# A change to a kernel

A Trainium2 kernel in raw Bass. Each change is traced through the code before it is run; then its result is given, and at the end why.

## The inputs

From the reference program:

~~~python
D_MODEL = 1024
BATCH = 1
SEQ = 256
DEPTH = 2
HEAD_DIM = 64
N_SB_HEADS = 12
SB_WIDTH = N_SB_HEADS * HEAD_DIM
N_MEM_HEADS = 4
MEM_WIDTH = N_MEM_HEADS * HEAD_DIM
MEM_TOKENS = 256
MIX_WIDTH = SB_WIDTH + MEM_WIDTH
POOL_WINDOWS = (2, 4, 8, 16)
N_POOL_GROUPS = len(POOL_WINDOWS)
POOL_WIDTH = SB_WIDTH
POOL_GROUP = POOL_WIDTH // N_POOL_GROUPS
D_FF = -(-8 * D_MODEL // (3 * 256)) * 256
SB_BLOCK = 128
N_A_LAYERS = DEPTH // 2
N_B_LAYERS = DEPTH - N_A_LAYERS
EPS = 1e-6
DEPTH_2 = 1
N_HEADS_A = 8
N_IDX_HEADS = 8
IDX_DIM = 32
TOPK_TOKENS = 256
N_HEADS_B = 8
N_KV_GROUPS_B = 2
HEADS_PER_GROUP = N_HEADS_B // N_KV_GROUPS_B
CMP_BLOCK = 32
CMP_STRIDE = 16
CMP_HIDDEN = 128
SLC_BLOCK = 64
N_SLC_BLOCKS = 16
WINDOW = 512
FORCED_SCORE = 1.0e4
N_BUCKETS = 32
MAX_DISTANCE = 128
D_FF_2 = 4 * D_MODEL
Q_BLOCK_A = 128
Q_BLOCK_B = 64
W_QA = N_HEADS_A * HEAD_DIM
W_KA = HEAD_DIM
W_VA = HEAD_DIM
W_QI = N_IDX_HEADS * IDX_DIM
W_KI = IDX_DIM
W_WI = N_IDX_HEADS
def setup_inputs(seed=0):
    out = dict(first_inputs(seed))
    for name, value in second_inputs(seed + 1).items():
        if name != "x":
            out[name + "_2"] = value
    return out
def setup_inputs(seed=0):
    import zlib
    import numpy as np
    out = dict(_drawn_inputs(seed))
    spreads = {}
    factors = {'mem_norm': 8.0,
     'kv_norm': 2.841,
     'b_norm_mix': 4.897,
     'norm_mix_2': 3.283,
     'cmp_pe_k_2': 8.0,
     'cmp_pe_v_2': 3.078,
     'norm_mlp_2': 3.141,
     'norm_final_2': 2.727}
    for name, (base, spread) in spreads.items():
        noise = np.random.default_rng([zlib.crc32(name.encode()), seed]).standard_normal(out[name].shape)
        drawn = base * np.exp(spread * noise) if base else spread * noise
        out[name] = __import__('jax').numpy.asarray(drawn.astype(out[name].dtype))
    for name, factor in factors.items():
        out[name] = (out[name] * factor).astype(out[name].dtype)
    return out
~~~

## The kernel

This version passes the check below. Parts that the changes do not touch are left out, as marked.

~~~python
from contextlib import ExitStack
import numpy as np
import concourse.bass as bass
from concourse import mybir
S = 256
D = 1024
P = 128
KC = D // P
FF1 = 2816
FF2 = 4096
SB = 768
HD = 64
UNIT = 2048
# ... lines 14 to 26 left out
U0, G0, EMPTIED_BY, PAIR = {}, {}, [], []
_u = 0
for _n, _c, _g, _e in JOBS:
    U0[_n], G0[_n] = _u, len(EMPTIED_BY)
# ... lines 31 to 34 left out
def emptied(g, engine):
    return EMPTIED_BY[:g + 1].count(engine)
# ... lines 37 to 39 left out
NGROW = 8 * len(GAMMAS) + SB // P
# ... lines 41 to 44 left out
A0 = {"mem_a": 0, "mem_b": 4, "nsa": 8, "dsa": 24}
O0 = {"mem_a": 0, "sb": 2, "mem_b": 8, "nsa": 10, "dsa": 14}
def build(nc, A):
# ... lines 48 to 50 left out
    with ctx:
        def sem(name):
            return ctx.enter_context(nc.semaphore(name))
        first = (nc.sbuf_base + 31) // 32 * 32
        plan = {"at": 0}
        def place(name, cols, dt=fp32, at=None):
            if at is None:
                at = plan["at"]
# ... lines 59 to 64 left out
        a_hi = place("a_hi", KC * S, f32r)
        a_lo = place("a_lo", KC * S, f32r)
        m_hi = place("m_hi", KC * S, f32r)
        m_lo = place("m_lo", KC * S, f32r)
        ident = place("ident", P)
        ident_r = place("ident_r", P, f32r)
        gam = place("gam", NGROW + 2)
# ... lines 72 to 77 left out
        kvm = place("kvm", 2 * 2 * 512)
# ... lines 79 to 99 left out
        projA = over("projA", 2 * D)
        memx = over("memx", 2 * D)
        qTA = over("qTA", 512)
        mkTA = over("mkTA", 512)
        poolT = over("poolT", 8 * S)
        poolM = over("poolM", 2 * 4 * S)
        wgrp = over("wgrp", 8 * 192)
        stage = over("stage", 512 + 16)
        gamrow = over("gamrow", P)
        relb = over("relb", 16)
        onehot = over("onehot", 512)
# ... lines 111 to 128 left out
        ps = ctx.enter_context(nc.psum_tensor("ps", [P, 8, 512], fp32))
        L0, TB, OB = 4, 6, 2
        s_raw = [sem(f"raw_loaded{i}") for i in range(NRAW)]
        s_hi, s_lo, s_mm = sem("hi_split"), sem("lo_split"), sem("unit_multiplied")
        s_gact, s_gdve = sem("groups_emptied_act"), sem("groups_emptied_dve")
        s_x, s_mem, s_cst, s_pin, s_out = (sem(n) for n in ("x_loaded", "mem_loaded", "consts_loaded",
                                                                  "pool_loaded", "out_stored"))
        s_tabp, s_tab, s_tabd, s_strip = sem("table_product"), sem("table_copied"), sem("table_stored"), sem("strips_loaded")
# ... lines 137 to 139 left out
        s_dve, s_act = sem("dve_chain"), sem("act_chain")
        s_gfin, s_tin, s_sbc = sem("final_gamma_loaded"), sem("table_inputs_loaded"), sem("sb_consts_loaded")
        s_pool, s_poolc, s_grp = sem("pooled"), sem("pooled_copied"), sem("grouped")
        s_ghi, s_glo = sem("grouped_hi"), sem("grouped_lo")
        s_qk, s_qkc = sem("qk_transposed"), sem("qk_copied")
        s_lg, s_m, s_e, s_p = sem("logits"), sem("row_max"), sem("exps"), sem("probs")
        s_pt, s_ptc, s_pv = sem("probs_transposed"), sem("probsT_copied"), sem("values_mixed")
        s_ohi, s_olo = sem("pair_hi"), sem("pair_lo")
        s_z, s_abs, s_sbe, s_sbl, s_tri, s_wt, s_sbpv = (sem(n) for n in ("sb_scores", "sb_negated", "sb_log1p",
            "sb_softplus", "sb_summed", "sb_weights", "sb_mixed"))
        s_neg, s_qkd, s_ptd = sem("sb_mask_rounded"), sem("qk_copied_dve"), sem("probsT_copied_dve")
# ... lines 151 to 166 left out
        def tok(t, cols, T):
            return t[:, T * cols:(T + 1) * cols]
        def ch(t, c, n=1):
            return t[:, c * S:(c + n) * S]
        def chT(t, c, T):
            return t[:, c * S + T * P:c * S + (T + 1) * P]
        def bank(b, lo=0, hi=512):
            return ps[:, b, lo:hi]
        def pair_banks(q, lo=0, hi=512):
            return ps[:, 2 * q:2 * q + 2, lo:hi]
# ... lines 177 to 182 left out
        memP = {"mem_a": memPA, "mem_b": memPB}
        m_max, m_sum, m_rec = ([tiny[:, 184 + 8 * k + 2 * h:186 + 8 * k + 2 * h] for h in range(4)] for k in range(3))
# ... lines 185 to 198 left out
        x2h, x2l = m_hi[:, 0:960], m_lo[:, 0:960]
        pc_v = pc[:, :].rearrange("p (h n) -> p h n", h=16)[:, :, 0:15]
        def prob_of(p, e, lo, hi):
            return prob[:, 768 * (p % 2) + 384 * e + lo:768 * (p % 2) + 384 * e + hi]
        def probT_of(p, e):
            return (pb, pt)[p % 2][:, 384 * e:384 * e + 384]
        def mem_probs(stage, h, lo=0, hi=512):
            return memP[stage][:, 512 * h + lo:512 * h + hi]
        def mem_probsT(h, lo=0, hi=512):
# ... lines 208 to 213 stand in the diff
        def _(sp):
            sp.dma_start(ident[:, :], A["ident"]).then_inc(s_cst, 16)
            sp.dma_start(gamrow[0:NGROW, :], A["gamma_rows"]).then_inc(s_cst, 16)
            sp.dma_start(x_sb[:, :].rearrange("p (t d) -> p t d", t=2),
                         A["x"].rearrange("(t p) d -> p t d", p=P)).then_inc(s_x, 16)
            def load(us, i, src, n=UNIT):
                if not (isinstance(i, int) and us + 4 * i < NRAW):
                    sp.wait_ge(s_mm, 4 * i + us - NRAW + 1)
                sp.dma_start(ring(raw, us)[:, 0:n], src).then_inc(s_raw[us % NRAW], 16)
            def job(name, lo=0, hi=None):
                for j in range(lo, hi or dict((n, c) for n, c, _, _ in JOBS)[name]):
# ... lines 225 to 230 left out
            sp.dma_start(memx[:, :].rearrange("p (t d) -> p t d", t=2),
                         A["mem"].rearrange("(t p) d -> p t d", p=P)).then_inc(s_mem, 16)
            job("in", 2, 4)
            sp.dma_start(poolM[:, :], A["pool"]).then_inc(s_pin, 16)
            sp.dma_start(wgrp[0:96, :].rearrange("p (c n) -> p c n", c=8),
                         A["a_w_group"].rearrange("g (c p) n -> p (g c) n", p=96)).then_inc(s_pin, 16)
            sp.dma_start(relb[0:32, :], A["rel_bias_2"]).then_inc(s_tin, 16)
            sp.dma_start(onehot[0:33, :], A["onehot"]).then_inc(s_tin, 16)
            for name in ("mem_a", "mem_b", "a_out"):
# ... lines 240 to 254 left out
            for T in range(2):
                sp.wait_ge(s_fin, T + 2)
                sp.dma_start(A["out"][T * P:(T + 1) * P, :], tok(xn, D, T)).then_inc(s_out, 16)
            sp.wait_ge(s_out, 32)
        @block.gpsimd
        def _(pool):
            pool.wait_ge(s_tab, 1)
            pool.dma_start(A["table"], stage[0:16, 0:512]).then_inc(s_tabd, 16)
            pool.wait_ge(s_mm, U0["b_down"] + 1)
            pool.dma_start(gfin[:, :], A["final_norm"].partition_broadcast(P)).then_inc(s_gfin, 16)
            pool.wait_ge(s_mm, U0["b_down"] + 11)
# ... lines 266 to 269 left out
            for n, kv in enumerate(("k", "v")):
                pool.dma_start(per[16 * n:16 * n + 16, :], A[f"cmp_pe_{kv}_2"].rearrange("(j r) d -> j (r d)", r=2))\
                    .then_inc(s_ind, 16)
                pool.dma_start(w2[:, HD * n:HD * n + HD], A[f"cmp_w2_{kv}_2"]).then_inc(s_ind, 16)
            pool.wait_ge(s_mm, U0["down2"] + 1)
            pool.dma_start(gfin[:, :], A["norm_final_2"].partition_broadcast(P)).then_inc(s_gfin, 16)
        @block.scalar
        def _(act):
            A_ = nc.scalar.activation
# ... lines 279 to 283 left out
            def split_hi(us, i=0, n=UNIT):
                act.wait_ge(s_raw[us % NRAW], 16 * (us // NRAW + 1) + 16 * i)
                if not (isinstance(i, int) and us + 4 * i < NRAW):
                    act.wait_ge(s_mm, 4 * i + us - NRAW + 1)
                A_(ring(w_hi, us)[:, 0:n], ring(raw, us)[:, 0:n], ACT.Copy).then_inc(s_hi, 1)
            def split_job(name, n):
                for j in range(n):
                    split_hi(U0[name] + j)
            def squares(name, src, nb):
                for T in range(2):
                    ins = A_(tok(xn, D, T)[:, 512 * nb:512 * nb + 512], tok(src, D, T)[:, 512 * nb:512 * nb + 512],
# ... lines 295 to 297 left out
            def transposed_hi(k, dsts, banks):
                for r in banks:
                    act.wait_ge(s_tp, 4 * k + r + 1)
                    for j in range(2):
                        for g, hi in dsts:
                            c = 2 * r + j
                            src = bank(4 + r, S * j, S * j + S)
                            if g is None:
                                ins = A_(ch(hi, c), src, ACT.Copy)
                            else:
                                ins = A_(ch(hi, c), src, ACT.Copy, scale=gam[:, g + c:g + c + 1])
                    ins.then_inc(s_nhi, 1)
            def enter_norm(norm, prev, set_, dsts, following):
                split_hi(U0[following])
                split_hi(U0[following] + 1)
                transposed_hi(SET[set_], dsts, (0, 1))
                act.wait_ge(s_gdve, emptied(G0[prev], "dve"))
                squares(norm, x_sb, 0)
                transposed_hi(SET[set_], dsts, (2, 3))
                split_hi(U0[following] + 2)
                act.wait_ge(s_gdve, emptied(G0[prev] + 1, "dve"))
                squares(norm, x_sb, 1)
# ... lines 320 to 337 stand in the diff
            A_(gam[:, 0:NGROW], bank(0, 0, NGROW), ACT.Copy).then_inc(s_gam, 1)
            act.wait_ge(s_gam, 1)
            def presplit(name):
                for j in range(2):
                    split_hi(U0[name] + j)
            def rest(name, n):
                for j in range(2, n):
                    split_hi(U0[name] + j)
            def empty_group(g, view, norm, func=ACT.Copy, hi=512):
                act.wait_ge(s_rst, NORM["mix2" if norm == "front" else norm] + 1)
                for T in range(2):
                    ins = A_(view[:, T], bank(2 * PAIR[g] + T, 0, hi), func, scale=rst[norm][:, T:T + 1])
                ins.then_inc(s_gact, 1)
            def both(t, cols, lo, n=512):
                return t[:, 0:2 * cols].rearrange("p (t n) -> p t n", t=2)[:, :, lo:lo + n]
            k_x, k_m = SET["a_mix"], SET["mem"]
            to_a, to_m = [(GCOL["a_norm_mix"], a_hi)], [(GCOL["mem_norm"], m_hi)]
            transposed_hi(k_x, to_a, range(3))
            split_hi(U0["in"])
            transposed_hi(k_x, to_a, (3,))
            split_hi(U0["in"] + 1)
# ... lines 359 to 362 left out
            split_hi(U0["in"] + 2)
            transposed_hi(k_m, to_m, (1,))
            split_hi(U0["in"] + 3)
            transposed_hi(k_m, to_m, (2,))
            split_hi(U0["mem_a"])
            transposed_hi(k_m, to_m, (3,))
            def empty_wide(name, dst, units, norm, then):
                act.wait_ge(s_mm, U0[name] + units)
                empty_group(G0[name], both(dst, D, 0), norm)
                split_hi(then)
                empty_group(G0[name] + 1, both(dst, D, 512), norm)
            empty_wide("in", projA, 4, "a_mix", U0["mem_a"] + 1)
            act.wait_ge(s_mem, 16)
            act.wait_ge(s_rst, 1)
            squares("mem", memx, 0)
            squares("mem", memx, 1)
            presplit("mem_b")
            act.wait_ge(s_mm, U0["mem_a"] + 2)
            empty_group(G0["mem_a"], both(kvm[:, 0:1024], 512, 0), "mem")
# ... lines 382 to 408 stand in the diff
                def body(bs, i, last=False, final=False, entry=False):
                    b_of = bs + 2 * i
                    if not last:
                        for q in range(1 if entry else 0, 1 if final else 2):
                            split_hi(U0[name] + 2 * bs + 2 + q, i)
                        if entry:
                            act.wait_ge(s_rst, NORM[norm] + 1)
                        act.wait_ge(s_mm, U0[name] + 2 * bs + 2 + 4 * i)
                        if not isinstance(b_of, int) or b_of >= 2:
                            act.wait_ge(s_gdve, emptied(G0[name] - 1, "dve") + b_of - 1)
                        for T in range(2):
                            g0 = 1024 * (bs % 2) + 256 * T
                            ins = A_(mlp_a[:, g0:g0 + 256], bank(2 * PAIR[G0[name] + bs] + T, 0, 256), ACT.Sigmoid,
                                     scale=rst[norm][:, T:T + 1])
                        ins.then_inc(s_sg, 1)
                        if final:
                            split_hi(U0[name] + 2 * bs + 3)
                    if last or not isinstance(b_of, int) or b_of >= 1:
                        b = bs - 1
                        act.wait_ge(s_ht, done + b + 1 + 2 * i)
                        A_(h_hi[:, bass.ds(512 * b + 1024 * i, 512)], bank(4 + b % 2), ACT.Copy).then_inc(s_hhi, 1)
# ... lines 430 to 436 left out
            enter_norm("a_ffn", "a_out", "a_ffn", [(GCOL["a_norm_ffn"], a_hi)], "a_gu")
# ... lines 438 to 440 left out
            for j in range(2, 10):
                split_hi(U0["a_down"] + j)
            split_hi(U0["a_down"] + 10)
            enter_norm("b_mix", "a_down", "b_mix", [(GCOL["kv_norm"], a_hi), (GCOL["b_norm_mix"], m_hi)], "kv")
            for b in range(3):
# ... lines 446 to 449 left out
                act.wait_ge(s_mm, U0["kv"] + 2 * b + 2)
# ... lines 451 to 462 left out
            A_(sb_neg_r[:, :], sb_neg, ACT.Copy).then_inc(s_neg, 1)
            q_copy(6, ch(qTB, 0, 2), 4, HD ** -0.5)
            act.wait_ge(s_mm, U0["q"] + 4)
            empty_group(G0["q"] + 1, both(qB, D, 512), "b_mix")
            def sb_softplus(p):
                powered = []
                for e in range(2):
# ... lines 470 to 472 left out
                    A_(v, v, ACT.Exp).then_inc(s_act, 1)
                    powered.append(chain[0])
                for e in range(2):
                    act.wait_ge(s_act, powered[e])
                    v = sb_half(sbE, p, e)
                    A_(v, v, ACT.Ln, bias=1.0).then_inc(s_sbe, 1)
            def sb_weights(p):
# ... lines 480 to 482 left out
                A_(sbW[:, 768 * (p % 2):768 * (p % 2) + 768].rearrange("p (z n) -> p z n", z=2),
                   ps[:, SB_BANK[p % 3]:SB_BANK[p % 3] + 2, 0:384], ACT.Exp).then_inc(s_wt, 1)
# ... lines 485 to 492 left out
            mem_exps("mem_b", 0)
            sb_weights(5)
            mem_exps("mem_b", 1)
            sb_hi(4)
            mem_exps("mem_b", 2)
            mem_copy("mem_b", 0)
            sb_hi(5)
            mem_exps("mem_b", 3)
# ... lines 501 to 513 left out
            for b in range(5):
                us = U0["front"] + 2 * b + 2
# ... lines 516 to 523 left out
                act.wait_ge(s_mm, min(us, U0["cmp"]))
                n = 512 if b < 4 else 192
                empty_group(G0["front"] + b, both(front, W_FRONT, 512 * b, n), "front", hi=n)
            act.wait_ge(s_gact, emptied(G0["front_rest"], "act"))
            A_(gb.rearrange("p (t n) -> p t n", t=2), both(front, W_FRONT, C_GB, 24), ACT.Sigmoid).then_inc(s_gb, 1)
            act.preload_act_table(ACT.Exp)
            act.wait_ge(s_peT, 1)
            A_(peT, bank(6, 0, 32), ACT.Copy).then_inc(s_pec, 1)
            act.wait_ge(s_x2p, 1)
            A_(x2h, pb[:, 0:960], ACT.Copy).then_inc(s_x2h, 1)
# ... lines 534 to 536 left out
            def index_relu(h):
# ... lines 538 to 540 left out
                A_(pt[:, 512 * (h % 2):512 * (h % 2) + 512], bank(L0 + h % 2), ACT.Relu).then_inc(s_rl, 1)
# ... lines 542 to 544 left out
            A_(gth, ga2, ACT.Tanh).then_inc(s_tanh, 1)
# ... lines 546 to 549 left out
            A_(vcmp, bank(7, 0, 128), ACT.Copy).then_inc(s_cmpc, 1)
            for h in range(4, 8):
                index_relu(h)
            def gate_block(b):
                act.wait_ge(s_mm, U0["gates"] + 2 * b + 2)
                empty_group(G0["gates"] + b, both(gates, 2 * D, 512 * b), "front")
            act.wait_ge(s_clm, 1)
            A_(pc_v, pc_v, ACT.Exp).then_inc(s_cex, 1)
            split_hi(U0["gates"] + 2)
            act.wait_ge(s_cpt, 1)
            A_(pct[:, :], bank(7), ACT.Copy).then_inc(s_cptc, 1)
            gate_block(0)
            n, a0 = len(CAUSAL_PAIRS), A0["nsa"]
            for p in range(n + 3):
                if 2 <= p < n + 2:
                    act.wait_ge(s_pv, a0 + 2 * p - 6)
                    for e in range(2):
                        act.wait_ge(s_pt, a0 + 2 * p - 3 + e)
                        A_(probT_of(p - 2, e), bank(TB + e, 0, 384), ACT.Copy).then_inc(s_ptc, 1)
                if p < n:
                    for e in range(2):
# ... lines 571 to 576 left out
                        ins.then_inc(s_e, 1)
# ... lines 578 to 583 left out
            act.wait_ge(s_gact, emptied(G0["gates"] + 3, "act"))
            for n in range(2):
                v = both(gates, 2 * D, D * n, D)
                A_(v, v, ACT.Sigmoid).then_inc(s_sig, 1)
# ... lines 588 to 594 left out
            def up2(bs, i, last=False, final=False, entry=False):
                b_of = bs + 2 * i
                if not last:
# ... lines 598 to 601 left out
                    act.wait_ge(s_mm, U0["up2"] + 2 * bs + 2 + 4 * i)
                    if not isinstance(b_of, int) or b_of >= 2:
                        act.wait_ge(s_hb, b_of - 1)
                    for T in range(2):
                        r0 = 1024 * (bs % 2) + 512 * T
                        ins = A_(mlp_a[:, r0:r0 + 512], bank(2 * PAIR[G0["up2"] + bs] + T), ACT.Relu,
                                 scale=rst["mlp2"][:, T:T + 1])
                    ins.then_inc(s_gact, 1)
# ... lines 610 to 626 left out
            for nb in range(2):
                act.wait_ge(s_gdve, emptied(G0["down2"] + nb, "dve"))
                squares("final2", x_sb, nb)
        @block.vector
        def _(dve):
            V = nc.vector
            chain = [0]
            def link(ins):
                chain[0] += 1
                ins.then_inc(s_dve, 1)
                dve.wait_ge(s_dve, chain[0])
            def split_lo(us, i=0, n=UNIT):
                dve.wait_ge(s_hi, us + 1 + 4 * i)
                V.tensor_tensor(ring(w_lo, us)[:, 0:n], ring(raw, us)[:, 0:n],
                                ring(w_hi, us)[:, 0:n].bitcast(fp32), ALU.subtract).then_inc(s_lo, 1)
            def presplit(name):
                for j in range(2):
                    split_lo(U0[name] + j)
# ... lines 645 to 647 left out
            def inverse_rms(name):
# ... lines 649 to 654 left out
                for step in range(3):
                    link(V.tensor_tensor(t1, y, y, ALU.mult))
                    link(V.scalar_tensor_tensor(t1, t1, -0.5, var, ALU.mult, ALU.mult))
                    ins = V.scalar_tensor_tensor(y, t1, 1.5, y, ALU.add, ALU.mult)
# ... lines 659 to 661 left out
            def transposed_lo(k, dsts, banks):
                for r in banks:
                    dve.wait_ge(s_nhi, 4 * k + r + 1)
                    for j in range(2):
                        for g, hi, lo in dsts:
                            c = 2 * r + j
                            src, h = bank(4 + r, S * j, S * j + S), ch(hi, c).bitcast(fp32)
                            if g is None:
                                ins = V.tensor_tensor(ch(lo, c), src, h, ALU.subtract)
                            else:
                                ins = V.scalar_tensor_tensor(ch(lo, c), src, gam[:, g + c:g + c + 1], h,
                                                             ALU.mult, ALU.subtract)
                    ins.then_inc(s_nlo, 1)
            def half_done(name, nb, units):
                if nb == 0:
                    dve.wait_ge(s_half, HALF[name] + 1)
                else:
                    dve.wait_ge(s_mm, U0[name] + units)
            def add_to_x(name, units, nb):
                half_done(name, nb, units)
                v = x_sb[:, :].rearrange("p (t n) -> p t n", t=2)[:, :, 512 * nb:512 * nb + 512]
                V.tensor_tensor(v, v, pair_banks(PAIR[G0[name] + nb]), ALU.add).then_inc(s_gdve, 1)
            def enter_norm(norm, prev, units, set_, dsts, following):
                split_lo(U0[following])
                add_to_x(prev, units, 0)
                transposed_lo(SET[set_], dsts, (0,))
                add_to_x(prev, units, 1)
                transposed_lo(SET[set_], dsts, (1,))
                split_lo(U0[following] + 1)
# ... lines 691 to 700 stand in the diff
                ins.then_inc(s_dve, 1)
# ... lines 702 to 708 stand in the diff
                link(V.reciprocal(m_rec[h], m_sum[h]))
                for T in range(2):
                    v = mem_probs(stage, h, S * T, S * T + S)
                    ins = V.tensor_scalar(v, v, m_rec[h][:, T:T + 1], None, ALU.mult)
# ... lines 713 to 721 stand in the diff
            link(V.memset(pc[:, :], 0.0))
            dve.wait_ge(s_gam, 1)
            g1, g2 = GCOL["norm_mix_2"], GCOL["final_norm"]
            V.tensor_tensor(gam[:, g1:g1 + 8], gam[:, g1:g1 + 8], gam[:, g2:g2 + 8], ALU.mult).then_inc(s_dve, 1)
            chain[0] += 1
            k_x, k_m = SET["a_mix"], SET["mem"]
            to_a, to_m = [(GCOL["a_norm_mix"], a_hi, a_lo)], [(GCOL["mem_norm"], m_hi, m_lo)]
            transposed_lo(k_x, to_a, range(3))
            split_lo(U0["in"])
# ... lines 731 to 733 left out
            transposed_lo(k_m, to_m, (0,))
            split_lo(U0["in"] + 2)
            transposed_lo(k_m, to_m, (1,))
            split_lo(U0["in"] + 3)
            transposed_lo(k_m, to_m, (2,))
            split_lo(U0["mem_a"])
            transposed_lo(k_m, to_m, (3,))
            split_lo(U0["mem_a"] + 1)
# ... lines 742 to 762 stand in the diff
            def gated_dve(name, done, norm):
                def body(bs, i, last=False, final=False, entry=False):
                    b_of = bs + 2 * i
                    if not last:
                        for q in range(1 if entry else 0, 1 if final else 2):
                            split_lo(U0[name] + 2 * bs + 2 + q, i)
                        dve.wait_ge(s_sg, done + b_of + 1)
                        q = PAIR[G0[name] + bs]
                        g, h = (t[:, 1024 * (bs % 2):1024 * (bs % 2) + 512] for t in (mlp_a, mlp_b))
                        def times(dst, lo, sem_):
# ... lines 773 to 776 left out
                            ins.then_inc(sem_, 1)
# ... lines 778 to 808 left out
            def q_copy(k, dst, b):
                dve.wait_ge(s_qk, k + 1)
                V.tensor_scalar(dst, bank(b), HD ** -0.5, None, ALU.mult).then_inc(s_qkd, 1)
# ... lines 812 to 818 left out
            def sb_plus(p):
                for e in range(2):
# ... lines 821 to 823 left out
                    V.scalar_tensor_tensor(sb_half(sbL, p, e), bank(SB_BANK[p % 3] + e, 0, 384), 0.0,
                                           sb_half(sbE, p, e), ALU.max, ALU.add).then_inc(s_sbl, 1)
# ... lines 826 to 858 left out
            def final_rows(name, dst, load_no, sem_):
# ... lines 860 to 891 left out
            dve.wait_ge(s_mm, U0["cmp"] + 2)
# ... lines 893 to 922 left out
            for T in range(2):
                for odd in range(2):
                    v = pc[:, 256 * T:256 * T + 256].rearrange("p (h z n) -> p h z n", h=4, z=2)[:, :, odd, 0:15]
                    at = (8 + odd) * 384 + 224 + 128 * T
# ... lines 927 to 949 left out
            def top_taken(found):
                dve.wait_ge(s_dve, found)
# ... lines 952 to 954 left out
            for p in range(n + 3):
# ... lines 956 to 968 left out
                for k in range(TOP_STEPS.get(p, 0)):
                    if replaced:
                        dve.wait_ge(s_dve, replaced)
# ... lines 972 to 978 left out
                if p < n:
                    inverted = []
                    for e in range(2):
                        dve.wait_ge(s_e, a0 + 2 * p + e + 1)
                        inverted.append(marked(V.reciprocal(rrec[e], rsum[e])))
                    for e in range(2):
                        dve.wait_ge(s_dve, inverted[e])
# ... lines 986 to 997 left out
                if p == max(TOP_STEPS):
                    dve.wait_ge(s_dve, replaced)
# ... lines 1000 to 1004 left out
            dve.wait_ge(s_mm, U0["branch_a"] + 2)
            dve.wait_ge(s_sig, 1)
            for nb in range(2):
                v = gv[:, :, 512 * nb:512 * nb + 512]
                V.tensor_tensor(v, v, pair_banks(PAIR[G0["branch_a"] + nb]), ALU.mult).then_inc(s_gdve, 1)
# ... lines 1010 to 1012 left out
            for nb in range(2):
# ... lines 1014 to 1016 left out
                V.tensor_tensor(vb, vb, pair_banks(PAIR[G0["branch_b"] + nb]), ALU.mult).then_inc(s_gdve, 1)
                dve.wait_ge(s_gdve, emptied(G0["branch_b"] + nb, "dve"))
                V.tensor_tensor(va, va, vb, ALU.add).then_inc(s_mx, 1)
# ... lines 1020 to 1024 left out
            def up2(bs, i, last=False, final=False, entry=False):
                b_of = bs + 2 * i
                if not last:
                    for q in range(1 if entry else 0, 1 if final else 2):
                        split_lo(U0["up2"] + 2 * bs + 2 + q, i)
                    dve.wait_ge(s_gact, emptied(G0["up2"] - 1, "act") + b_of + 1)
# ... lines 1031 to 1057 left out
        def _(pe):
            MM = nc.tensor.matmul
            def group_free(g):
                before = [h for h in range(g) if PAIR[h] == PAIR[g]]
                if before:
                    e = EMPTIED_BY[before[-1]]
                    pe.wait_ge(s_gact if e == "act" else s_gdve, emptied(before[-1], e))
            def mult_pieces(us, pieces, parts, first, last, before=None, need=None):
                wp = [ring(t, us) for t in (w_hi, w_lo)]
                for n, (c, b, wd, off) in enumerate(pieces):
                    if before and n in before:
                        before[n]()
                    if need:
                        need(c)
                    for pn, (ap_, wp_) in enumerate(PASSES):
                        for T in range(2):
                            ins = MM(ps[:, b + T, 0:wd], chT(parts[ap_], c, T), wp[wp_][:, off:off + wd],
                                     start=(c == first and pn == 0), stop=(c == last and pn == 2))
                return ins
            def block_unit(us, i, q, g, parts, wd=512, nk=4, before=None, need=None):
                pe.wait_ge(s_lo, us + 1 + 4 * i)
                mult_pieces(us, [(nk * q + k, 2 * PAIR[g], wd, wd * k) for k in range(nk)], parts, 0, KC - 1,
                            before, need).then_inc(s_mm, 1)
            def wide_job(name, n, parts, c0=0, before=None, need=None, tail=None, between=None):
# ... lines 1082 to 1088 left out
                if between:
                    pe.wait_ge(s_lo, U0[name] + 1)
# ... lines 1091 to 1093 left out
                    columns(0, 1).then_inc(s_mm, 1)
# ... lines 1095 to 1102 left out
                for j in range(first_j, last_j):
                    us = U0[name] + j
                    pe.wait_ge(s_lo, us + 1)
# ... lines 1106 to 1110 left out
                    if j == n - 1 and name in HALF:
# ... lines 1112 to 1115 left out
                        columns(j, 1, (1,)).then_inc(s_mm, 1)
                    else:
                        mult_pieces(us, pieces, parts, *lim, before=calls, need=need)\
                            .then_inc(s_mm, 1)
                if last_j < n:
                    pe.wait_ge(s_lo, U0[name] + n - 1)
                    columns(n - 2, 0)
                    columns(n - 2, 1, (0,))
                    pe.wait_ge(s_lo, U0[name] + n)
                    columns(n - 1, 0).then_inc(s_half, 1)
                    columns(n - 2, 1, (1,)).then_inc(s_mm, 1)
# ... lines 1127 to 1129 left out
                    columns(n - 1, 1, (1,)).then_inc(s_mm, 1)
            def block_job(name, n, parts, before=None, need=None):
                for b in range(n):
                    group_free(G0[name] + b)
                    for q in range(2):
                        block_unit(U0[name] + 2 * b + q, 0, q, G0[name] + b, parts,
                                   before=before if b + q == 0 else None, need=need if b == 0 else None)
            def normed(set_):
                seen = set()
                def need(c):
# ... lines 1140 to 1151 left out
            def x_flips(prev, nb):
                def call():
                    pe.wait_ge(s_gdve, emptied(G0[prev] + nb, "dve"))
                    flips(lambda T: tok(x_sb, D, T), (2 * nb, 2 * nb + 1))
                return call
            MH, AH, HH = (m_hi, m_lo), (a_hi, a_lo), (h_hi, h_lo)
# ... lines 1158 to 1160 left out
            flips(lambda T: tok(x_sb, D, T), range(4))
            pe.wait_ge(s_gam, 1)
            def mem_flip(r):
                def call():
                    pe.wait_ge(s_mem, 16)
                    pe.wait_ge(s_nlo, 4 * SET["a_mix"] + r + 1)
                    flips(lambda T: tok(memx, D, T), (r,))
                return call
            wide_job("in", 4, AH, before={r: {3: mem_flip(r)} for r in range(4)}, need=normed("a_mix"))
            block_job("mem_a", 1, MH, need=normed("mem"))
            pe.wait_ge(s_pin, 32)
            pe.wait_ge(s_gact, emptied(G0["in"] + 1, "act"))
            for r in range(4):
                for c in (2 * r, 2 * r + 1):
                    o = S * (c % 2)
                    for T in range(2):
                        m0 = 1024 * T + S * (c // 2)
# ... lines 1178 to 1190 stand in the diff
                    n = min(P * c + P, 192 * g + 192) - at
# ... lines 1192 to 1198 stand in the diff
            def two_chunks(b, src):
                for c in range(2):
                    for T in range(2):
                        ins = nc.tensor.transpose(bank(b, S * c + P * T, S * c + P * T + P), src(c, T), ident[:, :])
# ... lines 1203 to 1224 stand in the diff
                    for M in range(2):
# ... lines 1226 to 1232 stand in the diff
                o = O0[stage] + p
                if o >= 2:
                    pe.wait_ge(s_olo, o - 1)
                pe.wait_ge(s_ptc, A0[stage] // 2 + p + 1)
                pe.wait_ge(s_ptd, A0[stage] // 2 + p + 1)
# ... lines 1238 to 1258 stand in the diff
                    b_of = bs + 2 * i
                    if isinstance(b_of, int):
                        group_free(G0[name] + bs)
                    else:
                        pe.wait_ge(s_gdve, emptied(G0[name] - 1, "dve") + b_of - 1)
                    start = isinstance(b_of, int) and bs == 0
                    for q in range(2):
                        block_unit(U0[name] + 2 * bs + q, i, q, G0[name] + bs, AH,
                                   before={2: x_flips(prev, 1)} if start and q == 0 else None,
                                   need=need if start else None)
                def flip(bs, i, bound=False):
                    b_of = bs + 2 * i
                    pe.wait_ge(s_gdve, emptied(G0[name] - 1, "dve") + b_of + 1)
# ... lines 1272 to 1291 left out
            a_last_flip = gated_pe("a_gu", 0, "a_ffn", "a_out")
# ... lines 1293 to 1298 left out
            def b_round(r, after):
                def call():
                    pe.wait_ge(s_gact, after)
# ... lines 1302 to 1337 left out
            def sb_values(p):
                o = O0["sb"] + p
                pe.wait_ge(s_wt, p + 1)
                pe.wait_ge(s_olo, o - 1)
                outs = [ps[64 * e:64 * e + 64, OB + o % 2, 0:S] for e in range(2)]
                for e in range(2):
                    v0 = SB + HD * (2 * p + e)
                    MM(outs[e], tok(kvB, 2 * SB, 0)[:, v0:v0 + HD], sb_half(sbW, p, e, 0, 256), start=True, stop=False)
                for e in range(2):
                    v0 = SB + HD * (2 * p + e)
# ... lines 1348 to 1376 left out
            pe.wait_ge(s_olo, O0["nsa"])
# ... lines 1378 to 1383 left out
            pe.wait_ge(s_gact, emptied(G0["front_rest"], "act"))
# ... lines 1385 to 1396 left out
            for r in range(8):
# ... lines 1398 to 1410 left out
                else:
                    c0 = (C_KS, C_KW)[r - 6]
                    flip64(b, 0, c0)
                    flip64(b, S, c0 + HD).then_inc(s_qk, 1)
            pe.wait_ge(s_x2, 1)
            pe.wait_ge(s_qkc, 15)
            for n in range(2):
                us = U0["cmp"] + n
                pe.wait_ge(s_lo, us + 1)
# ... lines 1420 to 1425 left out
                ins.then_inc(s_mm, 1)
# ... lines 1427 to 1466 left out
            def gate_piece(n):
                u, k = 2 + n // 4, n % 4
                us, g = U0["gates"] + u, G0["gates"] + u // 2
                if n % 8 == 0:
                    group_free(g)
                if k == 0:
                    pe.wait_ge(s_lo, us + 1)
                ins = mult_pieces(us, [(4 * (u % 2) + k, 2 * PAIR[g], 512, 512 * k)], AH, 0, KC - 1)
                if k == 3:
                    ins.then_inc(s_mm, 1)
# ... lines 1477 to 1494 left out
            def pair_transposes(p):
                pe.wait_ge(s_ptc, a0 + 2 * p - 4)
# ... lines 1497 to 1502 left out
            def pair_values(p):
                u = CAUSAL_PAIRS[p]
                o, v = u["out"], [tok(front, W_FRONT, T)[:, u["v"]:u["v"] + HD] for T in range(2)]
                pe.wait_ge(s_ptc, a0 + 2 * p - 2)
                if u["first"]:
                    pe.wait_ge(s_olo, o - 1)
# ... lines 1509 to 1517 left out
                for e in range(2):
                    MM(outs[e][:, P:S], v[1], probT_of(p, e)[:, S:S + P], start=False, stop=u["last"])\
                        .then_inc(s_pv, 1)
# ... lines 1521 to 1536 left out
            pe.wait_ge(s_olo, O0["dsa"] + 4)
# ... lines 1538 to 1543 left out
            wide_job("branch_b", 2, MH, c0=4, tail=mix_flips(0))
            wide_job("out2", 4, AH, before={0: {2: mix_flips(1)}}, need=normed("branches"), tail=x_flips("out2", 0))
            up_need = normed("mlp2")
            def up_mult(bs, i):
                b_of = bs + 2 * i
                if isinstance(b_of, int):
                    group_free(G0["up2"] + bs)
                else:
                    pe.wait_ge(s_gact, emptied(G0["up2"] - 1, "act") + b_of - 1)
                start = isinstance(b_of, int) and bs == 0
                for q in range(2):
                    block_unit(U0["up2"] + 2 * bs + q, i, q, G0["up2"] + bs, AH,
                               before={2: x_flips("out2", 1)} if start and q == 0 else None,
                               need=up_need if start else None)
# ... lines 1558 to 1567 left out
                ins.then_inc(s_ht, 1)
            up_mult(0, 0)
            up_mult(1, 0)
            up_flip(0, 0)
            with pe.Fori(0, 3) as i:
                up_mult(2, i)
                up_flip(1, i)
                up_mult(3, i)
                up_flip(2, i)
# ... lines 1577 to 1583 stand in the diff
    for h, branches in enumerate(heads):
        for n, b in enumerate(branches):
            end = h % 2 == 1 and n == len(branches) - 1
            out.append({"bias": None, "sel": False, "gate": None, "cmp": False, "head": h, "first": n == 0,
                        "last": n == len(branches) - 1, "pair": (o0 + h // 2, h % 2 == 0 and n == 0),
                        "end": (o0 + h // 2, chunk0 + h // 2) if end else None, **b})
    return out
KEYS = ((0, 128), (256, 512))
CAUSAL_PAIRS = []
for _h in range(0, 8, 2):
    _out = O0["nsa"] + _h // 2
    CAUSAL_PAIRS += [
        {"head": _h, "bias": 8 + _h, "gate": 8 + _h, "sel": False, "cmp": True, "q": 4, "k": 12 + _h // 4,
         "v": C_VS + HD * (_h // 4), "out": _out, "first": True, "last": False, "end": None},
        {"head": _h, "bias": 8 + _h, "gate": 16 + _h, "sel": False, "cmp": False, "q": 4, "k": 14 + _h // 4,
         "v": C_VW + HD * (_h // 4), "out": _out, "first": False, "last": True, "end": (_out, 4 + _h // 2)}]
for _h in range(0, 8, 2):
    _out = O0["dsa"] + _h // 2
    CAUSAL_PAIRS.append({"head": _h, "bias": _h, "gate": None, "sel": True, "cmp": False, "q": 0, "k": 10, "v": C_VA,
                         "out": _out, "first": True, "last": True, "end": (_out, _h // 2)})
# ... lines 1604 to 1607 left out
def _constants():
# ... lines 1609 to 1626 left out
    onehot = np.zeros((33, 512), np.float32)
# ... lines 1628 to 1674 left out
~~~

## The check

Each version is built for the chip and then run in the instruction-level simulator with its race detector on. The run must end, and the outputs must be finite and agree with the reference within bounds. A version can fail by a data race, a semaphore race, a deadlock, NaN or inf, wrong values, a read of memory that it has not written, or a refusal by the build. The simulator fills memory that was never written with NaN and refuses most reads of bytes that still belong to an earlier tile.

## Change 1, to the kernel above

~~~diff
--- before.py
+++ after.py
@@ -208,6 +208,8 @@
             return (pb, pt)[h // 2][:, 512 * (h % 2) + lo:512 * (h % 2) + hi]
         def sb_half(t, p, e, lo=0, hi=384):
             return t[:, 768 * (p % 2) + 384 * e + lo:768 * (p % 2) + 384 * e + hi]
+        def out_bank(o):
+            return MEM_OUT[o] if o in MEM_OUT else 2 + o % 2
         block = ctx.enter_context(nc.Block())
         PASSES = ((0, 0), (0, 1), (1, 0))
         @block.sync
@@ -320,18 +322,18 @@
             def mem_exps(stage, h):
                 act.wait_ge(s_m, A0[stage] + h + 1)
                 for T in range(2):
-                    ins = A_(mem_probs(stage, h, S * T, S * T + S), bank(MEM_L[h // 2] + h % 2, S * T, S * T + S), ACT.Exp,
+                    ins = A_(mem_probs(stage, h, S * T, S * T + S), bank(MEM_L[stage][h // 2] + h % 2, S * T, S * T + S), ACT.Exp,
                              bias=m_max[h][:, T:T + 1], accum_out=m_sum[h][:, T:T + 1])
                 ins.then_inc(s_e, 1)
             def mem_copy(stage, p):
                 act.wait_ge(s_pt, A0[stage] + 2 * p + 1)
-                A_(mem_probsT(2 * p), bank(MEM_T[p]), ACT.Copy).then_inc(s_ptc, 1)
+                A_(mem_probsT(2 * p), bank(MEM_T[stage][p]), ACT.Copy).then_inc(s_ptc, 1)
             def mem_hi(stage, p):
-                pair_hi((O0[stage] + p, 6 + p), s_pv, A0[stage] + 2 * p + 2)
-            def pair_hi(end, sem_, val):
+                pair_hi((O0[stage] + p, 6 + p), s_pv, A0[stage] + 2 * p + 2, a_hi if stage == "mem_a" else m_hi)
+            def pair_hi(end, sem_, val, into=m_hi):
                 o, c = end
                 act.wait_ge(sem_, val)
-                A_(ch(m_hi, c), bank(OB + o % 2, 0, S), ACT.Copy).then_inc(s_ohi, 1)
+                A_(ch(into, c), bank(out_bank(o), 0, S), ACT.Copy).then_inc(s_ohi, 1)
             act.wait_ge(s_cst, 32)
             A_(ident_r[:, :], ident[:, :], ACT.Copy).then_inc(s_idr, 1)
             act.wait_ge(s_gamT, 1)
@@ -382,27 +384,34 @@
             for r in range(4):
                 act.wait_ge(s_pool, r + 1)
                 A_(poolT[0:96, 512 * r:512 * r + 512], ps[0:96, 4 + r, :], ACT.Copy).then_inc(s_poolc, 1)
-            act.wait_ge(s_mm, U0["mem_b"] + 2)
-            empty_group(G0["mem_b"], both(kvm[:, 1024:2048], 512, 0), "mem")
-            presplit("a_out")
-            for c in range(6):
+            def grouped_hi(c):
                 act.wait_ge(s_grp, c + 1)
                 g = 8 * len(GAMMAS) + c
-                A_(ch(m_hi, c), bank(c % 4, 0, S), ACT.Copy, scale=gam[:, g:g + 1]).then_inc(s_ghi, 1)
+                A_(ch(a_hi, c), bank(c % 2, 0, S), ACT.Copy, scale=gam[:, g:g + 1]).then_inc(s_ghi, 1)
             def q_copy(k, dst, b, scale):
                 act.wait_ge(s_qk, k + 1)
                 A_(dst, bank(b), ACT.Copy, scale=scale).then_inc(s_qkc, 1)
+            q_copy(0, qTA[:, :], 4, HD ** -0.5)
+            q_copy(1, mkTA[:, :], 5, 1.0)
+            split_hi(U0["a_out"])
             act.wait_ge(s_tabp, 1)
             A_(stage[0:16, 0:512], ps[0:16, 6, 0:512], ACT.Copy).then_inc(s_tab, 1)
-            q_copy(0, qTA[:, :], 4, HD ** -0.5)
-            q_copy(1, mkTA[:, :], 5, 1.0)
+            grouped_hi(0)
+            split_hi(U0["a_out"] + 1)
+            grouped_hi(1)
             mem_exps("mem_a", 0)
             mem_exps("mem_a", 1)
+            grouped_hi(2)
             mem_exps("mem_a", 2)
+            grouped_hi(3)
+            mem_exps("mem_a", 3)
             mem_copy("mem_a", 0)
-            mem_exps("mem_a", 3)
+            grouped_hi(4)
             mem_copy("mem_a", 1)
+            grouped_hi(5)
             mem_hi("mem_a", 0)
+            act.wait_ge(s_mm, U0["mem_b"] + 2)
+            empty_group(G0["mem_b"], both(kvm[:, 1024:2048], 512, 0), "mem")
             mem_hi("mem_a", 1)
             rest("a_out", 4)
             def gated_act(name, done, norm):
@@ -691,10 +700,10 @@
                 transposed_lo(SET[set_], dsts, (2, 3))
                 split_lo(U0[following] + 2)
                 inverse_rms(norm).then_inc(s_rst, 1)
-            def pair_lo(end):
+            def pair_lo(end, hi=m_hi, lo=m_lo):
                 o, c = end
                 dve.wait_ge(s_ohi, o + 1)
-                V.tensor_tensor(ch(m_lo, c), bank(OB + o % 2, 0, S), ch(m_hi, c).bitcast(fp32),
+                V.tensor_tensor(ch(lo, c), bank(out_bank(o), 0, S), ch(hi, c).bitcast(fp32),
                                 ALU.subtract).then_inc(s_olo, 1)
             def marked(ins):
                 chain[0] += 1
@@ -702,7 +711,7 @@
                 return chain[0]
             def mem_max(stage, h):
                 dve.wait_ge(s_lg, A0[stage] + h + 1)
-                V.tensor_reduce(m_max[h], bank(MEM_L[h // 2] + h % 2).rearrange("p (t n) -> p t n", t=2),
+                V.tensor_reduce(m_max[h], bank(MEM_L[stage][h // 2] + h % 2).rearrange("p (t n) -> p t n", t=2),
                                 AX.X, ALU.max, negate=True).then_inc(s_m, 1)
             def mem_norm(stage, h):
                 dve.wait_ge(s_e, A0[stage] + h + 1)
@@ -713,9 +722,9 @@
                 ins.then_inc(s_p, 1)
             def mem_copy(stage, p):
                 dve.wait_ge(s_pt, A0[stage] + 2 * p + 2)
-                V.tensor_copy(mem_probsT(2 * p + 1), bank(MEM_T[p] + 1)).then_inc(s_ptd, 1)
+                V.tensor_copy(mem_probsT(2 * p + 1), bank(MEM_T[stage][p] + 1)).then_inc(s_ptd, 1)
             def mem_lo(stage, p):
-                pair_lo((O0[stage] + p, 6 + p))
+                pair_lo((O0[stage] + p, 6 + p), *((a_hi, a_lo) if stage == "mem_a" else (m_hi, m_lo)))
             V.memset(relb[32:33, :], NEG).then_inc(s_dve, 1)
             V.memset(cw[:, 60:80], 0.0).then_inc(s_dve, 1)
             chain[0] += 2
@@ -742,21 +751,27 @@
             inverse_rms("mem").then_inc(s_rst, 1)
             presplit("mem_b")
             presplit("a_out")
-            for c in range(6):
+            def grouped_lo(c):
                 dve.wait_ge(s_ghi, c + 1)
                 g = 8 * len(GAMMAS) + c
-                V.scalar_tensor_tensor(ch(m_lo, c), bank(c % 4, 0, S), gam[:, g:g + 1], ch(m_hi, c).bitcast(fp32),
+                V.scalar_tensor_tensor(ch(a_lo, c), bank(c % 2, 0, S), gam[:, g:g + 1], ch(a_hi, c).bitcast(fp32),
                                        ALU.mult, ALU.subtract).then_inc(s_glo, 1)
+            grouped_lo(0)
+            grouped_lo(1)
             mem_max("mem_a", 0)
             mem_max("mem_a", 1)
             mem_max("mem_a", 2)
             mem_norm("mem_a", 0)
             mem_max("mem_a", 3)
             mem_norm("mem_a", 1)
+            grouped_lo(2)
             mem_norm("mem_a", 2)
+            grouped_lo(3)
+            mem_norm("mem_a", 3)
             mem_copy("mem_a", 0)
-            mem_norm("mem_a", 3)
+            grouped_lo(4)
             mem_copy("mem_a", 1)
+            grouped_lo(5)
             mem_lo("mem_a", 0)
             mem_lo("mem_a", 1)
             rest("a_out", 4)
@@ -1178,13 +1193,20 @@
                         ins = MM(ps[0:96, 4 + r, o + P * T:o + S], tok(projA, D, T)[:, 96 * c:96 * c + 96],
                                  poolM[:, m0 + P * T:m0 + S], start=(T == 0), stop=(T == 1))
                 ins.then_inc(s_pool, 1)
-            block_job("mem_b", 1, MH)
-            pe.wait_ge(s_gact, emptied(G0["mem_b"], "act"))
-            for c in range(6):
+            def memory_piece(n):
+                us = U0["mem_b"] + n // 4
+                if n == 0:
+                    group_free(G0["mem_b"])
+                if n % 4 == 0:
+                    pe.wait_ge(s_lo, us + 1)
+                ins = mult_pieces(us, [(n, 2 * PAIR[G0["mem_b"]], 512, 512 * (n % 4))], MH, 0, KC - 1)
+                if n % 4 == 3:
+                    ins.then_inc(s_mm, 1)
+            def grouped(c):
                 if c == 0:
                     pe.wait_ge(s_poolc, 4)
-                if c >= 4:
-                    pe.wait_ge(s_glo, c - 3)
+                if c >= 2:
+                    pe.wait_ge(s_glo, c - 1)
                 at = P * c
                 while at < P * c + P:
                     g = at // 192
@@ -1192,7 +1214,7 @@
                     for cc in range(2):
                         k = 2 * g + cc
                         p0 = at - P * c
-                        ins = MM(ps[p0:p0 + n, c % 4, 0:S], wgrp[0:96, 192 * k + at - 192 * g:192 * k + at - 192 * g + n],
+                        ins = MM(ps[p0:p0 + n, c % 2, 0:S], wgrp[0:96, 192 * k + at - 192 * g:192 * k + at - 192 * g + n],
                                  poolT[0:96, S * k:S * k + S], start=(cc == 0), stop=(cc == 1))
                     at += n
                 ins.then_inc(s_grp, 1)
@@ -1203,22 +1225,17 @@
                 ins.then_inc(s_qk, 1)
             def mem_keys(l):
                 return lambda c, T: kvm[:, 1024 * l + 512 * T + P * c:1024 * l + 512 * T + P * c + P]
-            pe.wait_ge(s_tin, 32)
-            pe.wait_ge(s_dve, 3)
-            MM(ps[0:16, 6, 0:512], relb[0:33, :], onehot[0:33, :], start=True, stop=True).then_inc(s_tabp, 1)
-            two_chunks(4, lambda c, T: tok(projA, D, T)[:, SB + P * c:SB + P * c + P])
-            two_chunks(5, mem_keys(0))
             def mem_logits(stage, p, qT, mkT):
                 for T in range(2):
                     for e in range(2):
                         r = slice(64 * e, 64 * e + 64)
-                        ins = MM(bank(MEM_L[p] + e, S * T, S * T + S), qT[r, S * p + P * T:S * p + P * T + P],
+                        ins = MM(bank(MEM_L[stage][p] + e, S * T, S * T + S), qT[r, S * p + P * T:S * p + P * T + P],
                                  mkT[r, S * p:S * p + S], start=True, stop=True)
                         if T:
                             ins.then_inc(s_lg, 1)
             def mem_transposes(stage, p):
                 if p:
-                    pe.wait_ge(s_e, A0[stage] + 2)
+                    pe.wait_ge(s_e, A0[stage] + 4 if stage == "mem_a" else A0[stage] + 2)
                 for e in range(2):
                     h = 2 * p + e
                     pe.wait_ge(s_p, A0[stage] + h + 1)
@@ -1226,7 +1243,7 @@
                         for T in range(2):
                             o = S * M + P * T
                             lo = S * T + P * M
-                            ins = nc.tensor.transpose(bank(MEM_T[p] + e, o, o + P), mem_probs(stage, h, lo, lo + P),
+                            ins = nc.tensor.transpose(bank(MEM_T[stage][p] + e, o, o + P), mem_probs(stage, h, lo, lo + P),
                                                       ident[:, :])
                     ins.then_inc(s_pt, 1)
             def mem_values(stage, l, p):
@@ -1238,21 +1255,46 @@
                 for M in range(2):
                     for e in range(2):
                         v0 = 1024 * l + 512 * M + 256 + HD * (2 * p + e)
-                        ins = MM(ps[64 * e:64 * e + 64, OB + o % 2, 0:S], kvm[:, v0:v0 + HD],
+                        ins = MM(ps[64 * e:64 * e + 64, out_bank(o), 0:S], kvm[:, v0:v0 + HD],
                                  mem_probsT(2 * p + e, S * M, S * M + S), start=(M == 0), stop=(M == 1))
                         if M:
                             ins.then_inc(s_pv, 1)
+            memory_piece(0)
+            pe.wait_ge(s_poolc, 1)
+            two_chunks(4, lambda c, T: tok(projA, D, T)[:, SB + P * c:SB + P * c + P])
+            pe.wait_ge(s_poolc, 2)
+            pe.wait_ge(s_gact, emptied(G0["mem_a"], "act"))
+            two_chunks(5, mem_keys(0))
+            memory_piece(1)
+            pe.wait_ge(s_tin, 32)
+            pe.wait_ge(s_dve, 3)
+            pe.wait_ge(s_poolc, 3)
+            MM(ps[0:16, 6, 0:512], relb[0:33, :], onehot[0:33, :], start=True, stop=True).then_inc(s_tabp, 1)
+            grouped(0)
+            memory_piece(2)
+            grouped(1)
             pe.wait_ge(s_qkc, 2)
-            pe.wait_ge(s_glo, 6)
             pe.wait_ge(s_tab, 1)
             mem_logits("mem_a", 0, qTA, mkTA)
             mem_logits("mem_a", 1, qTA, mkTA)
+            memory_piece(3)
+            grouped(2)
+            memory_piece(4)
+            grouped(3)
+            memory_piece(5)
             mem_transposes("mem_a", 0)
+            grouped(4)
+            memory_piece(6)
             mem_values("mem_a", 0, 0)
             mem_transposes("mem_a", 1)
+            grouped(5)
+            memory_piece(7)
             mem_values("mem_a", 0, 1)
-            pe.wait_ge(s_olo, 2)
-            wide_job("a_out", 4, MH, tail=x_flips("a_out", 0))
+            pe.wait_ge(s_glo, 6)
+            def mixed_a(c):
+                if c >= 6:
+                    pe.wait_ge(s_olo, c - 5)
+            wide_job("a_out", 4, AH, need=mixed_a, tail=x_flips("a_out", 0))
             def gated_pe(name, done, set_, prev):
                 need = normed(set_)
                 def mult(bs, i):
@@ -1577,7 +1619,10 @@
             wide_job("down2", 16, HH, need=lambda c: pe.wait_ge(s_hlo, 22 + c // 4 + 1),
                      between=lambda: up_flip(7, 0))
 B_ROUNDS = [("k", 0), ("k", 2), ("k", 4), ("m", 0), ("q", 0), ("q", 2), ("q", 4), ("q", 6)]
-SB_BANK, MEM_L, MEM_T = (6, 0, 4), (6, 0), (4, 6)
+SB_BANK = (6, 0, 4)
+MEM_L = {"mem_a": (6, 4), "mem_b": (6, 0)}
+MEM_T = {"mem_a": (6, 4), "mem_b": (4, 6)}
+MEM_OUT = {0: 6, 1: 4}
 CAUSAL = ((0, 128), (128, 384))
 def units_of(o0, chunk0, heads):
     out = []
~~~

### Trace

1. Hunks in order.
 - `out_bank(o)` added: outputs 0 and 1 go to `MEM_OUT` banks 6 and 4, others to `2 + o % 2`.
 - ACT helpers: `MEM_L`/`MEM_T` indexed by stage; mem_a pair results go to `a_hi`.
 - ACT sequence: `grouped_hi(c)` writes `a_hi` from bank `c % 2`, woven among q copies, exps and copies; the mem_b emptying moves to just before `mem_hi("mem_a", 1)`.
 - DVE helpers: `pair_lo` takes `hi` and `lo`; the bank tables change likewise.
 - DVE sequence: `grouped_lo(c)` writes `a_lo`, interleaved.
 - PE: `block_job("mem_b")` becomes `memory_piece(0..7)`; `grouped(c)` uses banks 0 and 1; `mem_transposes` p=1 waits for four exps in mem_a; new order; a_out reads `AH` with `need=mixed_a`.
 - Module tables `SB_BANK`, `MEM_L`, `MEM_T`, `MEM_OUT`.

2. Output banks. For the sb stage (o from 2) and mem_b (8, 9), `out_bank(o)` equals `OB + o % 2`, so those stages keep their banks. mem_b keeps `MEM_L` (6, 0) and `MEM_T` (4, 6). The defaults `m_hi`, `m_lo` serve later callers. Hidden users of the old integer tables cannot be examined.

3. Do the early writes to banks 4 to 7 overtake the pool copies? ACT copies bank 4+r with `s_poolc` r+1. PE waits 1 before `two_chunks(4, ...)`, 2 before `two_chunks(5, ...)`, 3 before the table product in bank 6, and `grouped(0)` waits 4 before anything touches bank 7. `two_chunks(5, mem_keys(0))` reads kvm[0:1024], and the wait on `emptied(G0["mem_a"], "act")` stands before it. Closed.

4. Banks of mem_a attention. Logits p=0 write 6 and 7: the table copy of bank 6 is covered by `s_tab` 1. Logits p=1 write 4 and 5: `s_qkc` 2 covers both q/k copies. Transposes p=0 write bank 6 after `s_p` 1 and bank 7 after `s_p` 2; each norm follows its exp, the last reader. Transposes p=1 write 4 and 5 after `s_e` 4 and `s_p` 3, 4, so logits 2 and 3 are dead. Values p=0 write bank 6 after `s_ptc` 1 and `s_ptd` 1; ACT's copy was of bank 6, DVE's of bank 7. Values p=1 write bank 4 after both counts reach 2. The two heads occupy partitions 0-63 and 64-127, different quadrants, so their `first_mm` clears stay apart, as the Trainium skill's PSUM page gives the zero region per bank and quadrant.

5. Grouped banks. `grouped(2)` reuses bank 0 after `s_glo` 1, `grouped(3)` bank 1 after 2, `grouped(5)` after 4. `grouped_lo(c)` waits for `s_ghi` c+1, so both readers are finished. Banks 0 and 1 also served "in" and perhaps mem_a; both emptyings are waited for earlier.

6. Does mem_b accumulate in banks 0 and 1 at the same time? `PAIR` is filled in left-out lines. `in` has two groups, mem_a one, mem_b one; an alternating pattern gives 0, 1, 0, 1, putting mem_b in banks 2 and 3. The printed lines do not prove this. Piece n uses unit `U0["mem_b"] + n // 4`, column offset `512 * (n % 4)`, with start at n=0 and stop at n=7: the arithmetic of `block_unit`. Other groups in between are in other banks under that pairing, so the open accumulation survives.

7. Operands of mem_b. PE reads `m_hi`/`m_lo` through piece 7, now much later. The old grouped results wrote those buffers; the new ones write `a_hi`/`a_lo`, and mem_a results do too. Their former PE reader is "in": ACT passed `act.wait_ge(s_mm, U0[name] + units)` before any grouped write, and DVE follows through `s_ghi`. The halves of mem data were waited for by `need=normed("mem")` in mem_a. Closed.

8. Deadlock walk. `s_raw[us % NRAW]` together with `16 * i` and a step of four units fits NRAW = 4; counting units gives in 0-3, mem_a 4-5, mem_b 6-7, a_out 8-11. ACT: q copies, split 8 (`s_mm` 5), table, `grouped_hi(0)`, split 9 (`s_mm` 6), `grouped_hi(1)`. PE reaches grouped 0 and 1 needing only `s_lo` 7, ready from `presplit("mem_b")`. DVE waits for `s_hi` 10 in its a_out presplit, then does `grouped_lo` 0 and 1. PE logits need `s_qkc` 2 and `s_tab` 1, already available.
 Middle: DVE max 0..2, norm 0, max 3, norm 1; ACT exps 0 and 1, `grouped_hi(2)`, exp 2, `grouped_hi(3)`, exp 3. `grouped(2)` needs `s_glo` 1 and `grouped(3)` needs 2; both came before max 0. PE transposes 0 need `s_p` 2. DVE goes on with lo 2, norm 2, lo 3, norm 3, copy 0, the last needing `s_pt` 2. `grouped(4)` needs `s_glo` 3, reached before.
 End: values 0 take `s_ptc` 1 and `s_ptd` 1, transposes 1 take `s_e` 4 and `s_p` 4, `grouped(5)` takes `s_glo` 4 from lo 3. ACT copy 1, hi 5, pair hi 0, then `s_mm` 8 from piece 7, which precedes values 1; pair hi 1 follows. Splits 10 and 11 need `s_mm` 7 and 8. No cycle.

9. a_out inputs. Chunks 0 to 5 are covered by `pe.wait_ge(s_glo, 6)`; chunk 6 requires `s_olo` 1 and chunk 7 `s_olo` 2. Does `columns` honour `need`? Its body is left out. out2 passes `need=normed("branches")` through the same four-unit helper, which suggests that the last chunks' waits are made there too.

10. Does enter_norm a_ffn overwrite `a_hi` while a_out still reads it? Previously a_out read `m_hi`, so this hazard is new. ACT writes rounds 0 and 1 (chunks 0 to 3) after the tail flips, possibly while the final columns run. Units n-2 and n-1 are 2 and 3, reading chunks 4 to 7, as four units over eight chunks imply. Rounds 2 and 3 need `x_flips(prev, 1)`, which waits for the second `add_to_x`, itself behind `s_mm` U0+4. `a_lo` follows `s_nhi`. Closed.

11. Bank reuse after mem_a. a_out's pairs go through `group_free`, which covers the late mem_b emptying, while `s_glo` 6 covers grouped readers. Tail flips write banks 4 and 5 only after DVE's first `add_to_x`, which comes after `mem_lo("mem_a", 1)` and therefore after both readers of bank 4. Bank 6 is later still. kvm[1024:2048] has no reader before mem_b attention.

12. Overlap in SBUF. Grouped matmuls now read `poolT` and `wgrp` while exps write `memPA` and copies write `pb`/`pt`. `poolT` and `wgrp` come from successive `over(...)` calls; where `memPA` lies is left out, so disjointness cannot be shown. No printed line makes them share bytes.

13. Weighing. The riskiest new access is the a_ffn write into `a_hi` under a_out's last columns, closed by rounds 0 and 1 touching only chunks 0 to 3 and by the second-half wait. Residual doubt sits in the hidden `PAIR` and `memPA` placement. No printed fault stands; the forecast is a pass.

Verdict before the run: it passes the check (chance of passing: 80 in 100).

### Result

The version passed the check.

## Why change 1 passed

A near version failed with a data race:

~~~text
PsumBankConflict: PSUM bank conflict (core 0): Activation READ(ps) and the earlier PE WRITE(ps) both use PSUM bank 1, partitions 0-31, and nothing orders them: the earlier instruction is PE instruction #302 and engine Activation is only synchronized with PE instructions through #288.
Prior Instruction I-3464 :  PE Matmult out=[dt.float32@ps_set+512:[[4096, 128], [1, 512]]] in=[dt.float32r@w_lo_49_set:[[8192, 128], [1, 512]], dt.float32r@a_hi_53_set+128:[[2048, 128], [1, 128]]] start_tensor_calc=False stop_tensor_calc=False tile_size=(128, 128) tile_position=(0, 0) 
[cut]
~~~

From that version to this one:

~~~diff
--- before.py
+++ after.py
@@ -1291,9 +1291,8 @@
             memory_piece(7)
             mem_values("mem_a", 0, 1)
-            there = set()
+            pe.wait_ge(s_glo, 6)
             def mixed_a(c):
-                if c not in there:
-                    there.add(c)
-                    pe.wait_ge(*((s_glo, c + 1) if c < 6 else (s_olo, c - 5)))
+                if c >= 6:
+                    pe.wait_ge(s_olo, c - 5)
             wide_job("a_out", 4, AH, need=mixed_a, tail=x_flips("a_out", 0))
             def gated_pe(name, done, set_, prev):
~~~

The easiest break is where PE leaves the grouped products and starts `a_out`. `grouped(5)` leaves its product in bank 1 (`c % 2`), still to be read by ACT in `grouped_hi(5)` and by DVE in `grouped_lo(5)`. `mem_values("mem_a", 0, 1)` waits for `s_ptc` 2 and `s_ptd` 2. ACT and DVE signal these just before `grouped_hi(5)` and `grouped_lo(5)`, so they cover the readers of bank 0 but not those of bank 1. `group_free` waits only on emptied groups.

`pe.wait_ge(s_glo, 6)` closes this: `grouped_lo(5)` waits for `s_ghi` 6, so the count covers both readers.

The near version replaced that line with per-chunk waits. Chunk 0 needed only `s_glo` 1, while `mult_pieces` writes `b + T`, banks 0 and 1, at once. Its message shows that write: output `ps` +512 (bank 1), operand `a_hi` +128 (chunk 0, T=1). The ACT reader's line is cut; it is likely `grouped_hi(5)`. The deciding rule, that engines must be ordered on a shared bank and quadrant, comes from the message and from the Trainium skill's PSUM page. On a chip the near version could raise `PSUM_COLLISION` (not run).

The trace in hindsight. The forecast was right. Step 11 holds the deciding closure, "`s_glo` 6 covers grouped readers", but in half a sentence; step 13 ranked the `a_hi` overwrite as riskiest instead, while the near run failed on bank 1. Step 8 is false in "PE reaches grouped 0 and 1 needing only `s_lo` 7": PE also waits there for `s_poolc` 4, `s_tin` 32, `s_dve` 3 and the mem_a `s_gact` count, all raised without help from these products, so no cycle follows. The other printed counts recount correctly. Steps 6 (`PAIR`), 8 (NRAW = 4), 9 and 10 (`columns`) and 12 (`memPA`) rested on left-out lines; the pass settles for the simulator that none of them causes a failure.

To carry over. When scratch products are moved into PSUM banks that the next matmul group uses, check that its first write waits for the last reader of every bank it touches: readiness of the first input chunk does not free the output bank.
